# A change to a kernel

A Trainium2 kernel in Tile. Each change is traced through the code before it is run; then its result is given, and at the end why.

## The inputs

From the reference program:

~~~python
D_MODEL = 1024
BATCH = 1
SEQ = 1024
DEPTH = 1
N_ATT_HEADS = 8
HEAD_DIM = 64
ATT_WIDTH = N_ATT_HEADS * HEAD_DIM
Q_BLOCK = 128
CONV_WIDTH = 512
CONV_K = 3
N_GROUPS = 4
EXPERTS_PER_GROUP = 4
N_EXPERTS = N_GROUPS * EXPERTS_PER_GROUP
TOP_K_IN_GROUP = 2
D_EXPERT = 256
PLE_DIM = 256
EPS = 1e-6
NEG_INF = -1e30
PROJ_SIZES = (ATT_WIDTH, ATT_WIDTH, ATT_WIDTH, N_ATT_HEADS,
              CONV_WIDTH, CONV_WIDTH, CONV_WIDTH, D_MODEL, D_MODEL)
PROJ_WIDTH = 3 * ATT_WIDTH + N_ATT_HEADS + 3 * CONV_WIDTH + 2 * D_MODEL
kernel_name = "hybrid_fox_shortconv_hmoe_block"
_drawn_inputs = setup_inputs
def setup_inputs(seed: int = 0) -> dict:
    key = jax.random.key(seed)
    ks = jax.random.split(key, 24)
    L, D = DEPTH, D_MODEL
    f32 = jnp.float32
    def nrm(k, shape, scale):
        return jax.random.normal(k, shape, f32) * scale
    def gain(k, shape):
        return 1.0 + 0.05 * jax.random.normal(k, shape, f32)
    return {
        "x": nrm(ks[0], (BATCH, SEQ, D), 1.0),
        "p": nrm(ks[1], (DEPTH, BATCH, SEQ, PLE_DIM), 1.0),
        "attn_norm_g": gain(ks[2], (L, D)),
        "w_in": nrm(ks[3], (L, D, PROJ_WIDTH), D ** -0.5),
        "b_f": 1.0 + 3.0 * jax.random.uniform(ks[4], (L, N_ATT_HEADS), f32),
        "q_norm_g": gain(ks[5], (L, HEAD_DIM)),
        "k_norm_g": gain(ks[6], (L, HEAD_DIM)),
        "conv_w": nrm(ks[7], (L, CONV_K, CONV_WIDTH), CONV_K ** -0.5),
        "w_out_att": nrm(ks[8], (L, ATT_WIDTH, D), ATT_WIDTH ** -0.5),
        "w_out_conv": nrm(ks[9], (L, CONV_WIDTH, D), CONV_WIDTH ** -0.5),
        "w_o": nrm(ks[10], (L, D, D), D ** -0.5),
        "ffn_norm_g": gain(ks[11], (L, D)),
        "w_rg": nrm(ks[12], (L, D, N_GROUPS), D ** -0.5),
        "b_rg": nrm(ks[13], (L, N_GROUPS), 0.01),
        "w_re": nrm(ks[14], (L, D, N_EXPERTS), D ** -0.5),
        "b_re": nrm(ks[15], (L, N_EXPERTS), 0.01),
        "w_gate": nrm(ks[16], (L, N_EXPERTS, D, D_EXPERT), D ** -0.5),
        "w_up": nrm(ks[17], (L, N_EXPERTS, D, D_EXPERT), D ** -0.5),
        "w_down": nrm(ks[18], (L, N_EXPERTS, D_EXPERT, D), D_EXPERT ** -0.5),
        "ple_norm_g": gain(ks[19], (L, D)),
        "w_pg": nrm(ks[20], (L, D, D), D ** -0.5),
        "w_ple": nrm(ks[21], (L, PLE_DIM, D), PLE_DIM ** -0.5),
    }
def setup_inputs(seed=0):
    import zlib
    import numpy as np
    out = dict(_drawn_inputs(seed))
    spreads = {}
    factors = {'q_norm_g': 4.421, 'k_norm_g': 4.69, 'b_rg': 7.815, 'b_re': 7.338, 'ple_norm_g': 6.962}
    for name, (base, spread) in spreads.items():
        noise = np.random.default_rng([zlib.crc32(name.encode()), seed]).standard_normal(out[name].shape)
        drawn = base * np.exp(spread * noise) if base else spread * noise
        out[name] = __import__('jax').numpy.asarray(drawn.astype(out[name].dtype))
    for name, factor in factors.items():
        out[name] = (out[name] * factor).astype(out[name].dtype)
    return out
~~~

## The kernel

This version passes the check below. Parts that the changes do not touch are left out, as marked.

~~~python
from contextlib import ExitStack
import concourse.bass as bass
import concourse.tile as tile
from concourse import mybir
from concourse.bass import ds
from concourse._compat import with_exitstack
F32 = mybir.dt.float32
F32R = mybir.dt.float32r
BF = mybir.dt.bfloat16
FP16 = mybir.dt.float16
I32 = mybir.dt.int32
AF = mybir.ActivationFunctionType
ALU = mybir.AluOpType
AX = mybir.AxisListType
PSUM = bass.MemoryType.PSUM
S = 1024
D = 1024
NT = 8
H = 8
DH = 64
PAIRS = 4
E = 16
C = 176
EPS = 1e-6
EARLY = [26, 27, 28, 29, 30, 31, 31, 31]
WARM = 60
LOOK = 300
GPOOL = [3, 4, 5, 6, 7]
XGB = 4
POB = 4
NEG = -1e30
@with_exitstack
def trunk_layer(ctx: ExitStack, tc: tile.TileContext, x, wq0, wq, wc, wgb, wga, wA, wB, wo, wr,
                we, wpg, wple, pT, vecs, gains, out, dbg=None):
    nc = tc.nc
    dbg = dbg or {}
    def dump(name, ap, dst=None):
        if name in dbg:
            nc.sync.dma_start(dbg[name] if dst is None else dst(dbg[name]), ap)
    def f(ap):
        return ap.bitcast(F32)
    def pool(stack, name, bufs=1, **kw):
        return stack.enter_context(tc.tile_pool(name=name, bufs=bufs, reuse_waits="tile", **kw))
    const = pool(ctx, "const")
    ps = pool(ctx, "ps", space=PSUM)
    yatt = tc.dram_tile([4, 128, S], F32, name="yatt")
    sga_d = tc.dram_tile([8, 128, S], F32, name="sga")
    cgb_d = tc.dram_tile([8, 128, S], F32, name="cgb")
    h2_d = tc.dram_tile([S, D], F32, name="h2d")
    mark_d = tc.dram_tile([1, 1], F32, name="mark")
    pl_d = tc.dram_tile([S, D], F32, name="pld")
    JB = C // 128
    Y_d = tc.dram_tile([E * C, D], F32, name="Yd")
    Yo_d = tc.dram_tile([(8 - JB) * E * 128, D], F32, name="Yod")
    brow = [tc.dram_tile([8, 256 * (s + 1)], F32, name=f"brow{s}") for s in range(4)]
    vt = const.tile([128, 48], F32, name="vt")
    nc.sync.dma_start(vt, vecs)
    gq = const.tile([128, 1], F32, name="gq")
    nc.vector.tensor_scalar(gq, vt[:, 0:1], DH ** -0.5, None, op0=ALU.mult)
    gk = vt[:, 1:2]
    identF = const.tile([128, 128], F32, name="identF")
    nc.gpsimd.memset(identF, 1.0)
    nc.gpsimd.affine_select(identF, identF, pattern=[[1, 128]], compare_op=ALU.is_equal, fill=0.0,
                            base=0, channel_multiplier=-1)
    identB = const.tile([128, 128], BF, name="identB")
# ... lines 66 to 68 left out
    maskB = const.tile([128, 128], BF, name="maskB")
# ... lines 70 to 72 left out
    mh = const.tile([128, 1], F32, name="mh")
    nc.vector.memset(mh, -0.5)
    def rsqrt(dst, src, n, parts, bias=EPS):
        nc.vector.tensor_scalar(dst, src, 1.0 / n, bias, op0=ALU.mult, op1=ALU.add)
        nc.gpsimd.tensor_tensor(dst, dst, mh.to_broadcast(parts), op=ALU.pow)
    def split(hi, lo, src, lo_eng=None):
        nc.scalar.activation(hi, src, AF.Copy)
        (lo_eng or nc.vector).tensor_tensor(lo, src, f(hi), op=ALU.subtract)
    def mm3(acc, whi, wlo, xhi, xlo, k, nk):
        nc.tensor.matmul(acc, lhsT=whi, rhs=xhi, start=k == 0, stop=False)
        nc.tensor.matmul(acc, lhsT=whi, rhs=xlo, start=False, stop=False)
        nc.tensor.matmul(acc, lhsT=wlo, rhs=xhi, start=False, stop=k == nk - 1)
    def bank(tag, bufs):
        return ps.tile([128, 512], F32, name=tag, tag=tag, bufs=bufs)
    def acc_bank():
        return bank("acc", 2)
    def tr_bank():
        return bank("tr", 2)
    def s_bank():
        return bank("s", 3)
    def o_bank():
        return bank("o", 1)
    def row_norm(work, xt, gb, ht, xg=None):
        junk = [s_bank(), s_bank()]
        ss = work.tile([128, 4], F32, name="rn_ss", bufs=2)
        for i in range(2):
            nc.scalar.activation(junk[i], xt[:, i * 512:(i + 1) * 512], AF.Square,
                                 accum_out=ss[:, i:i + 1])
        nc.vector.tensor_tensor(ss[:, 2:3], ss[:, 0:1], ss[:, 1:2], op=ALU.add)
        rsqrt(ss[:, 3:4], ss[:, 2:3], D, [128, 1])
        if gb is None:
            nc.scalar.activation(ht, xt if xg is None else xg, AF.Copy, scale=ss[:, 3:4])
        else:
            nc.vector.scalar_tensor_tensor(ht, xt, ss[:, 3:4], gb, op0=ALU.mult, op1=ALU.mult)
        return ss[:, 3:4]
    def transpose_split(src, hi, lo):
        for g in range(2):
            tr = tr_bank()
            for c in range(4):
                nc.tensor.transpose(tr[:, c * 128:(c + 1) * 128],
                                    src[:, (4 * g + c) * 128:(4 * g + c + 1) * 128], identF)
            t3 = tr.rearrange("p (c t) -> p c t", c=4)
            split(hi[:, 4 * g:4 * g + 4], lo[:, 4 * g:4 * g + 4], t3)
    hstack = ExitStack()
    hp = pool(hstack, "hT")
    hTh = hp.tile([128, 8, S], F32R, name="hTh")
    hTl = hp.tile([128, 8, S], F32R, name="hTl")
    astack = ExitStack()
    ap_ = pool(astack, "att", side="right")
    gA = ap_.tile([128, D], F32, name="base", bufs=3)
    ones8 = ap_.tile([8, 512], F32, name="ones8")
    nc.vector.memset(ones8, 1.0)
    cs = ap_.tile([8, S], F32, name="cs")
    def tokens_load(t):
        xt = ap_.tile([128, D], F32, name="P", bufs=5)
        nc.sync.dma_start(xt, x[t * 128:(t + 1) * 128, :])
        return xt
    def tokens_in(t, xt=None):
        if xt is None:
            xt = tokens_load(t)
        if t in GPOOL:
            nc.gpsimd.tensor_tensor(xg := ap_.tile([128, D], F32, name="base", bufs=3), xt, gA, op=ALU.mult)
            row_norm(ap_, xt, None, xg, xg)
            xt = xg
        else:
            row_norm(ap_, xt, gA, xt)
        dump("h", xt, lambda d: d[t * 128:(t + 1) * 128, :])
        transpose_split(xt, hTh[:, :, t * 128:(t + 1) * 128], hTl[:, :, t * 128:(t + 1) * 128])
    def wq_raw(p, k):
        raw = ap_.tile([128, 392], F32, name="wraw", bufs=3)
        if p == 0:
            nc.sync.dma_start(raw, wq0[:, k, :])
        else:
            nc.sync.dma_start(raw[:, :384], wq[p - 1, :, k, :])
        return raw
    def load_wq(p, raws=None):
        w = 392 if p == 0 else 384
        ws = []
        for k in range(8):
# ... lines 152 to 155 left out
            wh = ap_.tile([128, 392], F32R, name="wqh", bufs=9)
            wl = ap_.tile([128, 392], F32R, name="wql", bufs=9)
# ... lines 158 to 160 left out
    def project(p, t, w, ws, V, fz):
# ... lines 162 to 169 left out
        sq = ap_.tile([128, 256], F32, name="sq", bufs=2)
        nc.scalar.activation(sq, acc[:, :256], AF.Square)
        ss = ap_.tile([128, 8], F32, name="ss", bufs=2)
        nc.vector.tensor_reduce(ss[:, 0:4], sq.rearrange("p (h d) -> p h d", h=4), axis=AX.X, op=ALU.add)
        rsqrt(ss[:, 4:8], ss[:, 0:4], DH, [128, 4])
        qn = ap_.tile([128, 4, 2, DH], F32, name="qn", bufs=2)
        nc.vector.tensor_tensor(
            qn, acc[:, :256].rearrange("p (h d) -> p h d", h=4)[:, :, None, :].to_broadcast([128, 4, 2, DH]),
            ss[:, 4:8][:, :, None, None].to_broadcast([128, 4, 2, DH]), op=ALU.mult)
        vv = acc[:, 256:384].rearrange("p (h d) -> p h d", h=2)
        nc.scalar.activation(V[:, :, t, 0:DH], vv, AF.Copy)
        nc.vector.tensor_tensor(V[:, :, t, DH:], vv, f(V[:, :, t, 0:DH]), op=ALU.subtract)
        if p == 0:
            nc.scalar.activation(fz[:, t % 4, :], acc[:, 384:392], AF.Copy)
        return qn
    def finish(p, t, qn, Qh, Ql, K):
        i = t % 2
        tok = slice(t * 128, (t + 1) * 128)
        tr = tr_bank()
        for n in range(4):
            nc.tensor.transpose(tr[:, n * 128:(n + 1) * 128], qn[:, n].rearrange("p a d -> p (a d)"), identF)
        t4 = tr.rearrange("p (n t) -> p n t", n=4)
        q = slice(i * 128, (i + 1) * 128)
        nc.scalar.activation(Qh[:, :, q], t4[:, 0:2], AF.Copy, scale=gq)
        nc.vector.scalar_tensor_tensor(Ql[:, :, q], t4[:, 0:2], gq, f(Qh[:, :, q]),
                                       op0=ALU.mult, op1=ALU.subtract)
        nc.scalar.activation(K[:, :, tok], t4[:, 2:4], AF.Copy, scale=gk)
        nc.vector.scalar_tensor_tensor(K[64:128, :, tok], t4[64:128, 2:4], gk[64:128], f(K[64:128, :, tok]),
                                       op0=ALU.mult, op1=ALU.subtract)
    def forget(hf, fz):
        tmp = ap_.tile([128, 4, 512], F32, name="K", bufs=2)
        z, e, L, u = [tmp[:8, i] for i in range(4)]
        tr = tr_bank()
        for i in range(4):
            nc.tensor.transpose(tr[:8, i * 128:(i + 1) * 128], fz[:, i, :], identF)
        nc.vector.tensor_scalar(z, tr[:8], vt[:8, 34:35], None, op0=ALU.add)
        nc.vector.scalar_tensor_tensor(e, z, -1.0, z, op0=ALU.mult, op1=ALU.min)
        nc.scalar.activation(e, e, AF.Exp)
        nc.vector.tensor_scalar(u, e, 1.0, -1.0, op0=ALU.add, op1=ALU.add)
        nc.scalar.activation(L, e, AF.Ln, bias=1.0)
        nc.vector.tensor_tensor(e, e, u, op=ALU.subtract)
        nc.scalar.activation(u, L, AF.Exp, scale=-1.0)
        nc.vector.tensor_tensor(e, e, u, op=ALU.mult)
        nc.vector.tensor_tensor(L, L, e, op=ALU.add)
        nc.vector.scalar_tensor_tensor(L, z, 0.0, L, op0=ALU.min, op1=ALU.subtract)
        c0 = hf * 512
        nc.vector.tensor_tensor_scan(cs[:, c0:c0 + 512], ones8, L,
                                     0.0 if hf == 0 else cs[:, c0 - 1:c0], op0=ALU.mult, op1=ALU.add)
        rows = ap_.tile([128, 2, S], F32, name="V", bufs=2)
        for i, s in enumerate((2 * hf, 2 * hf + 1)):
            n = 256 * (s + 1)
            nc.gpsimd.tensor_scalar(rows[:8, i, :n], cs[:, :n], -1.0, cs[:, 256 * s:256 * s + 1],
                                    op0=ALU.mult, op1=ALU.add)
            nc.scalar.dma_start(brow[s], rows[:8, i, :n])
    def attend_s(p, s, hd, Qh, Ql, K):
        n = 256 * (s + 1)
        base = ap_.tile([128, S], F32, name="base", bufs=3)
        nc.sync.dma_start(base[:, :n], brow[s][2 * p + hd:2 * p + hd + 1, :].to_broadcast([128, n]))
        P = []
        for i in range(2):
            qt = 2 * s + i
            nk = (qt + 1) * 128
            pt = ap_.tile([128, S], F32, name="P", bufs=5)
            st = ap_.tile([128, 8], F32, name="st", bufs=4)
            q = slice(i * 128, (i + 1) * 128)
            nch = 0
            for c0 in range(0, n, 512):
                cw = min(512, n - c0)
                valid = min(cw, nk - c0)
                sb = s_bank()
                diag = c0 <= qt * 128 < c0 + cw
# ... lines 241 to 259 left out
    def attend_v(p, s, hd, P, V):
        ob = o_bank()
        for g in range(s + 1):
# ... lines 263 to 270 left out
            ph = ap_.tile([128, 2, 256], F32R, name="ph", bufs=3)
            pl = ap_.tile([128, 2, 256], F32R, name="pl", bufs=3)
# ... lines 273 to 284 left out
        yl = ap_.tile([128, 256], F32, name="yl", bufs=1)
        y = ap_.tile([64, 256], F32, name="yo", bufs=2)
# ... lines 287 to 293 left out
    LEAD = 7
    def block_in(m):
        p, t = blocks[m]
        if t == 0:
            W8[p] = load_wq(p, raw0 if p == 0 else None)
            st8["K", p] = ap_.tile([128, 2, S], F32R, name="K", bufs=2)
            st8["V", p] = ap_.tile([128, 2, 8, 128], F32R, name="V", bufs=2)
        if t % 2 == 0:
            s = t // 2
            st8["Q", p, s] = (ap_.tile([128, 2, 256], F32R, name="Qh", bufs=4),
                              ap_.tile([128, 2, 256], F32R, name="Ql", bufs=4))
            if p == 0 and s % 2 == 0:
                st8["f", s // 2] = ap_.tile([128, 4, 8], F32, name="fz", bufs=2)
        st8["qn", m] = project(p, t, *W8[p], st8["V", p], st8.get(("f", t // 4)))
    def block_out(m):
        p, t = blocks[m]
        finish(p, t, st8.pop(("qn", m)), *st8["Q", p, t // 2], st8["K", p])
        if p == 0 and t % 4 == 3:
            forget(t // 4, st8["f", t // 4])
    def scores(n):
        p, s, hd = units[n]
        st8["P", n] = attend_s(p, s, hd, *st8["Q", p, s], st8["K", p])
    def values(n):
        p, s, hd = units[n]
        attend_v(p, s, hd, st8.pop(("P", n)), st8["V", p])
    def early_gate(j):
        ws = []
        for k0 in range(0, 8, 3):
            kn = min(3, 8 - k0)
            raw = ap_.tile([128, 392], F32, name="wraw", bufs=3)
            nc.sync.dma_start(raw[:, :kn * 128], wga[j][:, k0 * 128:(k0 + kn) * 128])
            wh = ap_.tile([128, 392], F32R, name="wqh", bufs=9)
            wl = ap_.tile([128, 392], F32R, name="wql", bufs=9)
            split(wh[:, :kn * 128], wl[:, :kn * 128], raw[:, :kn * 128], nc.gpsimd)
            ws += [(wh[:, i * 128:(i + 1) * 128], wl[:, i * 128:(i + 1) * 128]) for i in range(kn)]
        sg = ap_.tile([128, S], F32, name="K", bufs=2)
# ... lines 330 to 370 left out
    yh = yp.tile([128, 4, S], F32R, name="yh")
    yl_ = yp.tile([128, 4, S], F32R, name="yl")
    cstack = ExitStack()
    cp = pool(cstack, "conv", side="right")
    def wpiece(pl_, src, kn, bufs, rawbufs):
        raw = pl_.tile([128, 1024], F32, name="wraw", bufs=rawbufs)
        nc.sync.dma_start(raw, src)
        wh = pl_.tile([128, 1024], F32R, name="wh", bufs=bufs)
        wl = pl_.tile([128, 1024], F32R, name="wl", bufs=bufs)
        split(wh, wl, raw)
        return (wh.rearrange("p (k m) -> p k m", k=kn), wl.rearrange("p (k m) -> p k m", k=kn))
    def feat_mm(wp, h):
        acc = acc_bank()
        for k in range(8):
            mm3(acc, wp[0][:, k], wp[1][:, k], hTh[:, k, h * 512:(h + 1) * 512],
                hTl[:, k, h * 512:(h + 1) * 512], k, 8)
        return acc
    wC = wpiece(cp, wc[0, 0], 8, 4, 3)
    bmh = cp.tile([128, 4, S], F32R, name="bmh")
    bml = cp.tile([128, 4, S], F32R, name="bml")
    sgs = [cp.tile([128, S], F32, name="sg", bufs=2)]
    for j in range(4):
# ... lines 393 to 396 left out
        Ct = cp.tile([128, S], F32, name="Ct", bufs=1)
        cu = cp.tile([128, S + 2], F32, name="cu", bufs=2)
        tt = cp.tile([128, S], F32, name="tt", bufs=2)
# ... lines 400 to 418 left out
    for j in range(8):
# ... lines 420 to 422 left out
        sg = sgs.pop() if sgs else cp.tile([128, S], F32, name="sg", bufs=2)
# ... lines 424 to 433 left out
    for p in range(4):
        yr = cp.tile([128, 1024], F32, name="wraw", bufs=3)
# ... lines 436 to 441 left out
    mTh = mp.tile([128, 8, S], F32R, name="mTh")
    mTl = mp.tile([128, 8, S], F32R, name="mTl")
# ... lines 444 to 446 left out
    late = [ep.tile([128, S], F32, name=n) for n in ("ga1", "gb1")]
    late += [ep.tile([128, S], F32R, name=n) for n in ("wh1", "wl1")]
    def gates_in(j):
        g = [late[i] if j == 1 else ep.tile([128, S], F32, name=f"g{'ab'[i]}{j % 2}") for i in range(2)]
        for t, d in zip(g, (sga_d, cgb_d)):
            nc.sync.dma_start(t, d[j])
        nc.scalar.activation(g[0], g[0], AF.Sigmoid)
        return g
    def wA_in(i):
        raw = ep.tile([128, 1024], F32, name="wraw")
        nc.sync.dma_start(raw, wA[i])
        wh, wl = late[2:] if i == 1 else [ep.tile([128, 1024], F32R, name=f"w{c}{i % 2}") for c in "hl"]
        split(wh, wl, raw)
        return [w.rearrange("p (k m) -> p k m", k=4) for w in (wh, wl)]
    with tc.high_priority(offset=LOOK):
        wAp = wA_in(0)
        gates = gates_in(0)
    for j in range(8):
# ... lines 465 to 468 left out
        for h in range(2):
# ... lines 470 to 474 left out
            nc.gpsimd.tensor_tensor(ga[:, hs], ga[:, hs], gb[:, hs], op=ALU.add)
            split(mTh[:, j, hs], mTl[:, j, hs], ga[:, hs])
    estack.close()
    ystack.close()
    xp = pool(ctx, "x2", side="right")
    x2 = xp.tile([128, NT, D], F32, name="x2")
    lg = xp.tile([128, NT, 20], F32, name="lg")
    for t in range(NT):
        nc.sync.dma_start(x2[:, t], x[t * 128:(t + 1) * 128, :])
    plep = pool(ctx, "ple", side="right")
    wpl = plep.tile([128, 2, D], F32, name="wpl")
    gp = pool(ctx, "route", side="right")
    rstack = ExitStack()
    rt = pool(rstack, "rt", side="right")
    pstack = ExitStack()
    plp0 = pool(pstack, "ple0", side="right")
    pTs = [pl_.tile([128, 2, 512], F32, name=f"pT{h}") for h, pl_ in enumerate((plp0, plep))]
    fstack = ExitStack()
    fp = pool(fstack, "fw", side="right")
    wrt = fp.tile([128, 8, 20], F32, name="wrt")
    nc.sync.dma_start(wrt, wr)
    nc.vector.tensor_tensor(wrt, wrt, vt[:, 40:48, None].to_broadcast([128, 8, 20]), op=ALU.mult)
    wos = []
    for k in range(8):
        raw = wp_.tile([128, D], F32, name="woraw", bufs=1)
        nc.sync.dma_start(raw, wo[:, k, :])
        wh = wp_.tile([128, D], F32R, name="woh", bufs=8)
        wl = wp_.tile([128, D], F32R, name="wol", bufs=8)
        split(wh, wl, raw)
        wos.append((wh, wl))
    def out_proj(t, h):
        tok = slice(t * 128, (t + 1) * 128)
        hs = slice(h * 512, (h + 1) * 512)
        a = acc_bank()
        for k in range(8):
            wh, wl = wos[k]
            nc.tensor.matmul(a, lhsT=mTh[:, k, tok], rhs=wh[:, hs], start=k == 0, stop=False)
            nc.tensor.matmul(a, lhsT=mTl[:, k, tok], rhs=wh[:, hs], start=False, stop=False)
            nc.tensor.matmul(a, lhsT=mTh[:, k, tok], rhs=wl[:, hs], start=False, stop=k == 7)
        nc.vector.tensor_tensor(x2[:, t, hs], a, x2[:, t, hs], op=ALU.add)
    def norm2(t):
        h2 = fp.tile([128, D], F32, name="h2", bufs=2)
        rs = row_norm(fp, x2[:, t], None, h2)
        nc.scalar.dma_start(h2_d[t * 128:(t + 1) * 128, :], h2)
        return rs
    def x2_t(t, g):
        xT = fp.tile([128, 4, 128], F32, name="x2T", bufs=2)
        tr = tr_bank()
        for c in range(4):
            nc.tensor.transpose(tr[:, c * 128:(c + 1) * 128], x2[:, t, (4 * g + c) * 128:(4 * g + c + 1) * 128], identF)
        if g:
            nc.vector.tensor_copy(xT.rearrange("p c t -> p (c t)"), tr)
        else:
            nc.scalar.activation(xT.rearrange("p c t -> p (c t)"), tr, AF.Copy)
        return xT
    def router_mm(t, xT, rs):
        rb = o_bank()
        for k in range(8):
            nc.tensor.matmul(rb[:, :20], lhsT=xT[k // 4][:, k % 4], rhs=wrt[:, k], start=k == 0, stop=k == 7)
        nc.vector.scalar_tensor_tensor(lg[:, t], rb[:, :20], rs, vt[:, 14:34], op0=ALU.mult, op1=ALU.add)
    def gt(name, shape, dt=F32):
        return gp.tile([128] + shape, dt, name=name)
    def bc(ap, shape):
        return ap.to_broadcast([128] + shape)
    V_ = nc.vector
    desc = gt("desc", [4])
# ... lines 541 to 558 left out
    slot = gt("slot", [2, NT])
    loc = gt("loc", [2, NT])
    loci = gt("loci", [2, NT], I32)
    NM = 16 * -(-C // 128)
    toki = gt("toki", [NM], I32)
    seen = gt("seen", [E], BF)
    CUT = 6
# ... lines 566 to 571 left out
    def slot_table(tb, new, n, a, b, last):
        w = b - a
        for c in range(2):
            for t in range(w):
                A = new([128], FP16)
                B = new([n], FP16)
                V_.tensor_scalar(A, lane, jlo[:, c, a + t:a + t + 1], None, op0=ALU.is_equal)
                V_.tensor_scalar(B, lane[:, :n], slot[:, c, a + t:a + t + 1], tokid[:, a + t:a + t + 1],
                                 op0=ALU.is_equal, op1=ALU.mult)
                nc.tensor.matmul(tb[:, :n], lhsT=A, rhs=B, start=c == 0 and t == 0 and a == 0,
                                 stop=last and c == 1 and t == w - 1)
    def place(ts, hi):
        V_.scalar_tensor_tensor(jlo[:, :, ts], hi, -128.0, rank[:, :, ts], op0=ALU.mult, op1=ALU.add)
        V_.scalar_tensor_tensor(slot[:, :, ts], hi, float(E), eid[:, :, ts], op0=ALU.mult, op1=ALU.add)
    def route(a, b, tb):
        n = b - a
        ts = slice(a, b)
        def tmp(name, shape, dt=F32):
            return rt.tile([128] + shape, dt, name=f"{name}{a}")
        x = lg[:, ts].rearrange("p t (s e) -> p (t s) e", e=4)
        G = tmp("G", [5 * n, 4, 4], BF)
        Q = tmp("Q", [5 * n, 4, 4], BF)
        xj, xi = bc(x[:, :, None, :], [5 * n, 4, 4]), bc(x[:, :, :, None], [5 * n, 4, 4])
        V_.tensor_tensor(Q, xj, xi, op=ALU.is_equal)
        V_.tensor_tensor(G, xj, xi, op=ALU.is_gt)
        V_.tensor_tensor(Q, Q, bc(low[:, None], [5 * n, 4, 4]), op=ALU.mult)
        V_.tensor_tensor(G, G, Q, op=ALU.add)
        cr = tmp("cr", [5 * n * 4])
        V_.tensor_reduce(cr, G.rearrange("p s i j -> p (s i) j"), axis=AX.X, op=ALU.add)
        R = tmp("R", [2, n, 5, 4], BF)
        V_.tensor_tensor(R.rearrange("p c t s e -> p c (t s e)"), bc(cr[:, None], [2, 20 * n]),
                         bc(both[:, :, None], [2, 20 * n]), op=ALU.is_equal)
        OH = tmp("OH", [2, n, 4, 4], BF)
# ... lines 605 to 633 left out
        slot_table(tb, lambda sh, dt: rt.tile([128] + sh, dt, name=f"oh{sh[0]}", bufs=4), NM,
# ... lines 635 to 664 left out
    for t in range(NT):
        out_proj(t, 0)
        if t:
            xT = [x2_t(t - 1, g) for g in range(2)]
        out_proj(t, 1)
        if t:
            router_mm(t - 1, xT, rs)
        rs = norm2(t)
        if t == 4:
            nc.sync.dma_start(wpl, wple)
            for h in range(2):
                nc.sync.dma_start(pTs[h], pT[:, :, h * 512:(h + 1) * 512])
        if t == CUT:
            gates1 = route(0, CUT, tb)
    with tc.high_priority():
        router_mm(NT - 1, [x2_t(NT - 1, g) for g in range(2)], rs)
        route2 = route(CUT, NT, tb)
        V_.tensor_copy(toki, tb[:, :NM])
    gates1()
    route2()
    dump("x2", x2, lambda d: d.rearrange("(t p) d -> p t d", p=128))
    dump("lg", lg)
    fstack.close()
    mstack.close()
    wq_ = pool(ctx, "wring")
    def wring(src):
        raw = wq_.tile([128, 1024], F32, name="wraw", bufs=2)
        nc.sync.dma_start(raw, src)
        wh = wq_.tile([128, 1024], F32R, name="wh", bufs=10)
        wl = wq_.tile([128, 1024], F32R, name="wl", bufs=10)
        split(wh, wl, raw)
        return wh, wl
    dump("toki", toki)
    dump("loci", loci)
# ... lines 699 to 703 left out
    cT = o_bank()
    nc.tensor.transpose(cT[:1, :128], cnt[:, 0:1], identF)
    cnt1 = gp.tile([1, 4], F32, name="cnt1")
    V_.tensor_reduce(cnt1[:, 0:1], cT[:1, :128], axis=AX.X, op=ALU.max)
    over = gp.tile([1, 1], I32, name="over")
    V_.tensor_scalar(over, cnt1[:, 0:1], float(C), None, op0=ALU.is_ge)
    def ple(t, po_pool):
        po = po_pool.tile([128, D], F32, name="po", bufs=POB if t < 4 else 2)
        for h in range(2):
            hs = slice(h * 512, (h + 1) * 512)
            a = acc_bank()
            for k in range(2):
                nc.tensor.matmul(a, lhsT=pTs[t // 4][:, k, (t % 4) * 128:(t % 4 + 1) * 128], rhs=wpl[:, k, hs],
                                 start=k == 0, stop=k == 1)
            if h or t < 4:
                nc.scalar.activation(po[:, hs], a, AF.Copy)
            else:
                V_.tensor_copy(po[:, hs], a)
        nc.scalar.dma_start(pl_d[t * 128:(t + 1) * 128, :], po)
    pop = pool(pstack, "po", side="right")
    for t in range(4):
        ple(t, pop)
    pstack.close()
    rstack.close()
    xstack = ExitStack()
    xq = pool(xstack, "moe", side="right")
    def wraw(src):
        raw = xq.tile([128, 1024], F32, name="wgu", bufs=5)
        nc.sync.dma_start(raw, src)
        return raw
    def expert_in(n, idx):
        tiles = [(0, 128)] if n <= 128 else [(0, 128), (128, n - 128)]
        xg = []
        for b, (o, r) in enumerate(tiles):
            xt = xq.tile([128, D], F32, name="xg", bufs=XGB)
            nc.gpsimd.indirect_dma_start(out=xt[:r], out_offset=None, in_=h2_d,
                                         in_offset=bass.IndirectOffsetOnAxis(ap=idx[b][:r], axis=0))
            xg.append(xt)
        return tiles, xg
    def expert_t(n, tiles, xg):
        xT = xq.tile([128, 8, C], F32, name="xT", bufs=2)
        for g in range(4):
            tr = tr_bank()
            t3 = tr.rearrange("p (c t) -> p c t", c=2)
            for c in range(2):
                d = 2 * g + c
                for b, (o, r) in enumerate(tiles):
                    nc.tensor.transpose(t3[:, c, o:o + r], xg[b][:r, d * 128:(d + 1) * 128], identF[:r, :r])
            if g % 2:
                for d in range(2 * g, 2 * g + 2):
                    nc.scalar.activation(xT[:, d, :n], t3[:, d % 2, :n], AF.Copy, scale=vt[:, 40 + d:41 + d])
            else:
                V_.tensor_tensor(xT[:, 2 * g:2 * g + 2, :n], t3[:, :, :n],
                                 bc(vt[:, 40 + 2 * g:42 + 2 * g, None], [2, n]), op=ALU.mult)
        return xT
    def expert_hid(n, xT, src, raws=None):
        hid = []
        for ft in range(2):
            ab = []
            for u in range(2):
                w = (raws.pop(0) if raws else wraw(src(2 * ft + u))).rearrange("p (k m) -> p k m", k=8)
                a = acc_bank() if u == 0 else bank("s", 3)
                for k in range(8):
                    nc.tensor.matmul(a[:, :n], lhsT=w[:, k], rhs=xT[:, k, :n], start=k == 0, stop=k == 7)
                ab.append(a)
            sg = xq.tile([128, C], F32, name="sg", bufs=2)
            nc.scalar.activation(sg[:, :n], ab[0][:, :n], AF.Sigmoid)
            V_.tensor_tensor(sg[:, :n], ab[0][:, :n], sg[:, :n], op=ALU.mult)
            V_.tensor_tensor(sg[:, :n], ab[1][:, :n], sg[:, :n], op=ALU.mult)
            hh = xq.tile([128, C], F32R, name="hh", bufs=4)
            hl = xq.tile([128, C], F32R, name="hl", bufs=4)
            split(hh[:, :n], hl[:, :n], sg[:, :n])
            hid.append((hh, hl))
        return hid
    def expert_out(tiles, hid, src, ydst, anchor=None):
        with ExitStack() as held:
            if anchor is not None:
                held.enter_context(tc.issue_after(anchor))
            wd = [wring(src(4)), wring(src(5))]
        for b, (o, r) in enumerate(tiles):
            yt = xq.tile([128, D], F32, name="yt", bufs=2)
            for h in range(2):
                hs = slice(h * 512, (h + 1) * 512)
                a = bank("s", 3)
                for k in range(2):
                    hh, hl = hid[k]
                    wh, wl = wd[k]
                    nc.tensor.matmul(a[:r], lhsT=hh[:, o:o + r], rhs=wh[:, hs], start=k == 0, stop=False)
                    nc.tensor.matmul(a[:r], lhsT=hl[:, o:o + r], rhs=wh[:, hs], start=False, stop=False)
                    nc.tensor.matmul(a[:r], lhsT=hh[:, o:o + r], rhs=wl[:, hs], start=False, stop=k == 1)
                if h:
                    nc.scalar.activation(yt[:r, hs], a[:r], AF.Copy)
                else:
                    V_.tensor_copy(yt[:r, hs], a[:r])
            nc.scalar.dma_start(ydst(b, r), yt[:r])
    def idx_of(e):
        return [toki[:, e:e + 1], toki[:, E + e:E + e + 1]]
    raws = [wraw(we[0, :, i * 1024:(i + 1) * 1024]) for i in range(4)]
    xin = {e: expert_in(C, idx_of(e)) for e in range(2)}
    mark = nc.sync.dma_start(mark_d, xin[0][1][1][0:1, 0:1])
    xTs = {0: expert_t(C, *xin[0])}
    wps = []
    for e in range(E):
        def src(i):
            return we[e, :, i * 1024:(i + 1) * 1024]
        if e >= E - 4:
            wps += [wring(wpg[:, k, :]) for k in range(2 * (e - E + 4), 2 * (e - E + 5))]
        if e + 2 < E:
            xin[e + 2] = expert_in(C, idx_of(e + 2))
        hid = expert_hid(C, xTs.pop(e), src, raws)
        if e + 1 < E:
            xTs[e + 1] = expert_t(C, *xin[e + 1])
        expert_out(xin.pop(e)[0], hid, src, lambda b, r: Y_d[e * C + b * 128:e * C + b * 128 + r, :],
                   mark.ins if e < 5 else None)
    ov = nc.values_load(over[0:1, 0:1], min_val=0, max_val=1,
                        skip_runtime_bounds_check_because="a comparison gives 0 or 1")
    with tc.If(ov > 0):
        tball = xq.tile([128, 128], I32, name="tball")
        thr = xq.tile([128, 7], F32, name="thr")
        nc.gpsimd.iota(thr, pattern=[[128, 7]], base=128, channel_multiplier=0, allow_small_or_imprecise_dtypes=True)
        cmp = xq.tile([128, 2 * NT, 7], F32, name="cmp")
        V_.tensor_tensor(cmp, bc(rank.rearrange("p c t -> p (c t)")[:, :, None], [2 * NT, 7]),
                         bc(thr[:, None, :], [2 * NT, 7]), op=ALU.is_ge)
        jhi = xq.tile([128, 2, NT], F32, name="jhi")
        V_.tensor_reduce(jhi.rearrange("p c t -> p (c t)"), cmp, axis=AX.X, op=ALU.add)
        place(slice(0, NT), jhi)
        tb2 = bank("s", 3)
        slot_table(tb2, lambda sh, dt: xq.tile([128] + sh, dt, name="xg", bufs=XGB), 128, 0, NT, True)
        V_.tensor_copy(tball, tb2[:, :128])
        with tc.For_i(JB * E, 8 * E, E) as jb:
            with tc.For_i(0, E) as ev:
                ix = xq.tile([128, 1], I32, name="ix")
                V_.tensor_copy(ix, tball[:, ds(jb + ev, 1)])
                def src(i):
                    return we[ds(ev, 1), :, i * 1024:(i + 1) * 1024].rearrange("a p m -> (a p) m")
                tl, xg = expert_in(128, [ix])
                hid = expert_hid(128, expert_t(128, tl, xg), src)
                expert_out(tl, hid, src, lambda b, r: Yo_d[ds((jb + ev - JB * E) * 128, 128), :])
        ro = xq.tile([128, 2, NT], F32, name="ro")
        go = xq.tile([128, 2, NT], F32, name="go")
        lo_ = xq.tile([128, 2, NT], I32, name="lo_")
        V_.scalar_tensor_tensor(go, rank, float(C), gate.rearrange("p t c -> p c t"), op0=ALU.is_ge, op1=ALU.mult)
        V_.tensor_scalar(ro, jhi, float(JB), float(-JB), op0=ALU.max, op1=ALU.add)
        V_.scalar_tensor_tensor(ro, ro, float(E), eid, op0=ALU.mult, op1=ALU.add)
        V_.scalar_tensor_tensor(ro, ro, 128.0, jlo, op0=ALU.mult, op1=ALU.add)
        V_.tensor_copy(lo_, ro)
        for t in range(NT):
            for c in range(2):
                yg = xq.tile([128, D], F32, name="xg", bufs=XGB)
                nc.gpsimd.indirect_dma_start(out=yg, out_offset=None, in_=Yo_d,
                                             in_offset=bass.IndirectOffsetOnAxis(ap=lo_[:, c, t:t + 1], axis=0))
                V_.scalar_tensor_tensor(x2[:, t], yg, go[:, c, t:t + 1], x2[:, t], op0=ALU.mult, op1=ALU.add)
    xstack.close()
    ip = pool(ctx, "fin", side="right")
    gP = ip.tile([128, D], F32, name="gP")
    nc.sync.dma_start(gP, gains[2:3, :].to_broadcast([128, D]))
    def mix(t):
        for c in range(2):
            yg = ip.tile([128, D], F32, name="yg", bufs=4)
            nc.gpsimd.indirect_dma_start(out=yg, out_offset=None, in_=Y_d,
                                         in_offset=bass.IndirectOffsetOnAxis(ap=loci[:, c, t:t + 1], axis=0))
            V_.scalar_tensor_tensor(x2[:, t], yg, gate_m[:, c, t:t + 1], x2[:, t], op0=ALU.mult, op1=ALU.add)
        h3 = ip.tile([128, D], F32, name="h3", bufs=2)
        row_norm(ip, x2[:, t], gP, h3)
        h3h = ip.tile([128, 8, 128], F32R, name="h3h", bufs=2)
        h3l = ip.tile([128, 8, 128], F32R, name="h3l", bufs=2)
        transpose_split(h3, h3h, h3l)
        return h3h, h3l
    def final(t, h3h, h3l):
        tok = slice(t * 128, (t + 1) * 128)
        plt = ip.tile([128, D], F32, name="plt", bufs=2)
        nc.sync.dma_start(plt, pl_d[tok, :])
        ot = ip.tile([128, D], F32, name="ot", bufs=2)
        for h in range(2):
            hs = slice(h * 512, (h + 1) * 512)
            a = acc_bank()
            for k in range(8):
                wh, wl = wps[k]
                nc.tensor.matmul(a, lhsT=h3h[:, k], rhs=wh[:, hs], start=k == 0, stop=False)
                nc.tensor.matmul(a, lhsT=h3l[:, k], rhs=wh[:, hs], start=False, stop=False)
                nc.tensor.matmul(a, lhsT=h3h[:, k], rhs=wl[:, hs], start=False, stop=k == 7)
            nc.scalar.activation(ot[:, hs], a, AF.Sigmoid)
            V_.tensor_tensor(ot[:, hs], ot[:, hs], plt[:, hs], op=ALU.mult)
            V_.tensor_tensor(ot[:, hs], ot[:, hs], x2[:, t, hs], op=ALU.add)
        nc.scalar.dma_start(out[0, tok, :], ot)
    with tc.high_priority():
        hs_ = mix(0)
    for t in range(4, NT):
        ple(t, ip)
    for t in range(NT):
        nx = mix(t + 1) if t + 1 < NT else None
        final(t, *hs_)
        hs_ = nx
def layouts(i):
# ... lines 898 to 900 left out
    def kmaj(w):
        return w.reshape(w.shape[0] // 128, 128, w.shape[1]).transpose(1, 0, 2)
    w_in = kmaj(a["w_in"][0])
    q, k, v, fl, B_, C_, u_, ga, gb = np.split(w_in, [512, 1024, 1536, 1544, 2056, 2568, 3080, 4104], axis=2)
    def pair(p):
        s = slice(p * 128, (p + 1) * 128)
        return [q[:, :, s], k[:, :, s], v[:, :, s]]
    def chunks(w, n):
        m = w.shape[2] // n
        return np.stack([w[:, :, j * m:(j + 1) * m].reshape(128, -1) for j in range(n)])
    o = {}
    o["x"] = a["x"][0]
    o["wq0"] = np.concatenate(pair(0) + [fl], axis=2)
    o["wq"] = np.stack([np.concatenate(pair(p), axis=2) for p in range(1, 4)])
    o["wc"] = np.stack([chunks(C_, 4), chunks(u_, 4), chunks(B_, 4)], axis=1)
    o["wgb"], o["wga"] = chunks(gb, 8), chunks(ga, 8)
    o["wA"], o["wB"] = chunks(kmaj(a["w_out_att"][0]), 4), chunks(kmaj(a["w_out_conv"][0]), 4)
    o["wo"] = kmaj(a["w_o"][0])
    o["wr"] = np.concatenate([kmaj(a["w_rg"][0]), kmaj(a["w_re"][0])], axis=2)
    ex = []
    for e in range(16):
        g, u = kmaj(a["w_gate"][0, e]), kmaj(a["w_up"][0, e])
        d = kmaj(a["w_down"][0, e])
        ex.append(np.concatenate([z[:, :, s].reshape(128, -1) for s in (slice(0, 128), slice(128, 256))
                                  for z in (g, u)] + [d[:, 0], d[:, 1]], axis=1))
    o["we"] = np.stack(ex)
    o["wpg"], o["wple"] = kmaj(a["w_pg"][0]), kmaj(a["w_ple"][0])
    o["pT"] = kmaj(a["p"][0, 0].T)
    vecs = np.zeros((128, 48), np.float32)
    vecs[:, 0] = np.tile(a["q_norm_g"][0], 2)
    vecs[:, 1] = np.tile(a["k_norm_g"][0], 2)
    for j in range(4):
        for t in range(3):
            vecs[:, 2 + 3 * j + t] = a["conv_w"][0, t, j * 128:(j + 1) * 128]
    vecs[:, 14:18] = a["b_rg"][0][None]
    vecs[:, 18:34] = a["b_re"][0][None]
    vecs[:8, 34] = a["b_f"][0]
    vecs[:, 40:48] = a["ffn_norm_g"][0].reshape(8, 128).T
    o["vecs"] = vecs
    o["gains"] = np.stack([a["attn_norm_g"][0], a["ffn_norm_g"][0], a["ple_norm_g"][0]])
    return {n: ac(z) for n, z in o.items()}
_ORDER = ["x", "wq0", "wq", "wc", "wgb", "wga", "wA", "wB", "wo", "wr", "we", "wpg", "wple", "pT", "vecs", "gains"]
def kernel(**inputs):
    import concourse.bacc as _bacc
    import concourse.tile as _tile
    from concourse import mybir as _mybir
    from concourse.bass_utils import run_bass_kernel_spmd as _run
    nc = _bacc.Bacc("TRN2", target_bir_lowering=False, num_devices=1)
    arrays, args = {}, []
    laid = layouts(inputs)
    for name in _ORDER:
        a = laid[name]
        arrays[f"in_{name}_dram"] = a
        args.append(nc.dram_tensor(f"in_{name}_dram", a.shape, _mybir.dt.from_np(a.dtype), kind="ExternalInput").ap())
    args.append(nc.dram_tensor("out_0_dram", (1, 1024, 1024), _mybir.dt.float32, kind="ExternalOutput").ap())
    with _tile.TileContext(nc) as tc:
        trunk_layer(tc, *args)
    r = _run(nc, [arrays], core_ids=[0])
    return r.results[0]["out_0_dram"]
~~~

## The check

Each version is built for the chip and then run in the instruction-level simulator with its race detector on. The run must end, and the outputs must be finite and agree with the reference within bounds. A version can fail by a data race, a semaphore race, a deadlock, NaN or inf, wrong values, a read of memory that it has not written, or a refusal by the build. The simulator fills memory that was never written with NaN and refuses most reads of bytes that still belong to an earlier tile. Tile gives a tile its slot at its first write; tiles of one tag take their slots in the order in which the code first writes them, while other ready work may be reordered; a deadlock over slots is found when the kernel is built.

## Change 1, to the kernel above

~~~diff
--- before.py
+++ after.py
@@ -23,8 +23,11 @@
 C = 176
 EPS = 1e-6
 EARLY = [26, 27, 28, 29, 30, 31, 31, 31]
-WARM = 60
+WARM = 30
 LOOK = 300
+RAWB = 4
+RING = 10
+PAD = 192
 GPOOL = [3, 4, 5, 6, 7]
 XGB = 4
 POB = 4
@@ -53,7 +56,7 @@
     Y_d = tc.dram_tile([E * C, D], F32, name="Yd")
     Yo_d = tc.dram_tile([(8 - JB) * E * 128, D], F32, name="Yod")
     brow = [tc.dram_tile([8, 256 * (s + 1)], F32, name=f"brow{s}") for s in range(4)]
-    vt = const.tile([128, 48], F32, name="vt")
+    vt = const.tile([128, 56], F32, name="vt")
     nc.sync.dma_start(vt, vecs)
     gq = const.tile([128, 1], F32, name="gq")
     nc.vector.tensor_scalar(gq, vt[:, 0:1], DH ** -0.5, None, op0=ALU.mult)
@@ -197,23 +200,23 @@
         nc.vector.scalar_tensor_tensor(K[64:128, :, tok], t4[64:128, 2:4], gk[64:128], f(K[64:128, :, tok]),
                                        op0=ALU.mult, op1=ALU.subtract)
     def forget(hf, fz):
-        tmp = ap_.tile([128, 4, 512], F32, name="K", bufs=2)
-        z, e, L, u = [tmp[:8, i] for i in range(4)]
+        tmp = ap_.tile([128, 5, 4, 8], F32, name="ft", bufs=1)
+        z, e, L, u, w = [tmp[:, i] for i in range(5)]
+        nc.vector.tensor_tensor(z, fz, vt[:, None, 48:56].to_broadcast([128, 4, 8]), op=ALU.add)
+        nc.vector.scalar_tensor_tensor(e, z, -1.0, z, op0=ALU.mult, op1=ALU.min)
+        nc.scalar.activation(e, e, AF.Exp)
+        nc.scalar.activation(L, e, AF.Ln, bias=1.0)
+        nc.vector.tensor_scalar(w, e, 1.0, None, op0=ALU.add)
+        nc.vector.scalar_tensor_tensor(u, w, -1.0, e, op0=ALU.add, op1=ALU.subtract)
+        nc.vector.reciprocal(w, w)
+        nc.vector.tensor_tensor(u, u, w, op=ALU.mult)
+        nc.vector.tensor_tensor(L, L, u, op=ALU.subtract)
+        nc.vector.scalar_tensor_tensor(L, z, 0.0, L, op0=ALU.min, op1=ALU.subtract)
         tr = tr_bank()
         for i in range(4):
-            nc.tensor.transpose(tr[:8, i * 128:(i + 1) * 128], fz[:, i, :], identF)
-        nc.vector.tensor_scalar(z, tr[:8], vt[:8, 34:35], None, op0=ALU.add)
-        nc.vector.scalar_tensor_tensor(e, z, -1.0, z, op0=ALU.mult, op1=ALU.min)
-        nc.scalar.activation(e, e, AF.Exp)
-        nc.vector.tensor_scalar(u, e, 1.0, -1.0, op0=ALU.add, op1=ALU.add)
-        nc.scalar.activation(L, e, AF.Ln, bias=1.0)
-        nc.vector.tensor_tensor(e, e, u, op=ALU.subtract)
-        nc.scalar.activation(u, L, AF.Exp, scale=-1.0)
-        nc.vector.tensor_tensor(e, e, u, op=ALU.mult)
-        nc.vector.tensor_tensor(L, L, e, op=ALU.add)
-        nc.vector.scalar_tensor_tensor(L, z, 0.0, L, op0=ALU.min, op1=ALU.subtract)
+            nc.tensor.transpose(tr[:8, i * 128:(i + 1) * 128], L[:, i], identF)
         c0 = hf * 512
-        nc.vector.tensor_tensor_scan(cs[:, c0:c0 + 512], ones8, L,
+        nc.vector.tensor_tensor_scan(cs[:, c0:c0 + 512], ones8, tr[:8],
                                      0.0 if hf == 0 else cs[:, c0 - 1:c0], op0=ALU.mult, op1=ALU.add)
         rows = ap_.tile([128, 2, S], F32, name="V", bufs=2)
         for i, s in enumerate((2 * hf, 2 * hf + 1)):
@@ -491,6 +494,8 @@
     pTs = [pl_.tile([128, 2, 512], F32, name=f"pT{h}") for h, pl_ in enumerate((plp0, plep))]
     fstack = ExitStack()
     fp = pool(fstack, "fw", side="right")
+    gF = fp.tile([128, D], F32, name="gF")
+    nc.sync.dma_start(gF, gains[1:2, :].to_broadcast([128, D]))
     wrt = fp.tile([128, 8, 20], F32, name="wrt")
     nc.sync.dma_start(wrt, wr)
     nc.vector.tensor_tensor(wrt, wrt, vt[:, 40:48, None].to_broadcast([128, 8, 20]), op=ALU.mult)
@@ -514,7 +519,7 @@
         nc.vector.tensor_tensor(x2[:, t, hs], a, x2[:, t, hs], op=ALU.add)
     def norm2(t):
         h2 = fp.tile([128, D], F32, name="h2", bufs=2)
-        rs = row_norm(fp, x2[:, t], None, h2)
+        rs = row_norm(fp, x2[:, t], gF, h2)
         nc.scalar.dma_start(h2_d[t * 128:(t + 1) * 128, :], h2)
         return rs
     def x2_t(t, g):
@@ -687,12 +692,12 @@
     fstack.close()
     mstack.close()
     wq_ = pool(ctx, "wring")
-    def wring(src):
-        raw = wq_.tile([128, 1024], F32, name="wraw", bufs=2)
+    def wring(src, lo_eng=None):
+        raw = wq_.tile([128, 1024], F32, name="wraw", bufs=RAWB)
         nc.sync.dma_start(raw, src)
-        wh = wq_.tile([128, 1024], F32R, name="wh", bufs=10)
-        wl = wq_.tile([128, 1024], F32R, name="wl", bufs=10)
-        split(wh, wl, raw)
+        wh = wq_.tile([128, 1024], F32R, name="wh", bufs=RING)
+        wl = wq_.tile([128, 1024], F32R, name="wl", bufs=RING)
+        split(wh, wl, raw, lo_eng)
         return wh, wl
     dump("toki", toki)
     dump("loci", loci)
@@ -708,7 +713,7 @@
     over = gp.tile([1, 1], I32, name="over")
     V_.tensor_scalar(over, cnt1[:, 0:1], float(C), None, op0=ALU.is_ge)
     def ple(t, po_pool):
-        po = po_pool.tile([128, D], F32, name="po", bufs=POB if t < 4 else 2)
+        po = po_pool.tile([128, D], F32, name="ot", bufs=POB if t < 4 else 3)
         for h in range(2):
             hs = slice(h * 512, (h + 1) * 512)
             a = acc_bank()
@@ -727,10 +732,6 @@
     rstack.close()
     xstack = ExitStack()
     xq = pool(xstack, "moe", side="right")
-    def wraw(src):
-        raw = xq.tile([128, 1024], F32, name="wgu", bufs=5)
-        nc.sync.dma_start(raw, src)
-        return raw
     def expert_in(n, idx):
         tiles = [(0, 128)] if n <= 128 else [(0, 128), (128, n - 128)]
         xg = []
@@ -741,7 +742,8 @@
             xg.append(xt)
         return tiles, xg
     def expert_t(n, tiles, xg):
-        xT = xq.tile([128, 8, C], F32, name="xT", bufs=2)
+        xT = xq.tile([128, 8, PAD + C], F32R, name="xT", bufs=2)
+        nc.gpsimd.memset(f(xT[:, :, n:PAD]), 0.0)
         for g in range(4):
             tr = tr_bank()
             t3 = tr.rearrange("p (c t) -> p c t", c=2)
@@ -749,23 +751,30 @@
                 d = 2 * g + c
                 for b, (o, r) in enumerate(tiles):
                     nc.tensor.transpose(t3[:, c, o:o + r], xg[b][:r, d * 128:(d + 1) * 128], identF[:r, :r])
-            if g % 2:
-                for d in range(2 * g, 2 * g + 2):
-                    nc.scalar.activation(xT[:, d, :n], t3[:, d % 2, :n], AF.Copy, scale=vt[:, 40 + d:41 + d])
-            else:
-                V_.tensor_tensor(xT[:, 2 * g:2 * g + 2, :n], t3[:, :, :n],
-                                 bc(vt[:, 40 + 2 * g:42 + 2 * g, None], [2, n]), op=ALU.mult)
+            split(xT[:, 2 * g:2 * g + 2, :n], xT[:, 2 * g:2 * g + 2, PAD:PAD + n], t3[:, :, :n])
         return xT
-    def expert_hid(n, xT, src, raws=None):
+    def gate_up(src):
+        return [wring(src(i)) for i in range(4)].__getitem__
+    def expert_hid(n, xT, ws):
         hid = []
         for ft in range(2):
             ab = []
             for u in range(2):
-                w = (raws.pop(0) if raws else wraw(src(2 * ft + u))).rearrange("p (k m) -> p k m", k=8)
+                wh, wl = [w.rearrange("p (k m) -> p k m", k=8) for w in ws(2 * ft + u)]
                 a = acc_bank() if u == 0 else bank("s", 3)
                 for k in range(8):
-                    nc.tensor.matmul(a[:, :n], lhsT=w[:, k], rhs=xT[:, k, :n], start=k == 0, stop=k == 7)
-                ab.append(a)
+                    def full():
+                        nc.tensor.matmul(a[:, :PAD + n], lhsT=wh[:, k], rhs=xT[:, k, :PAD + n], start=k == 0,
+                                         stop=k == 7)
+                    if k < 7:
+                        full()
+                    nc.tensor.matmul(a[:, :PAD], lhsT=wl[:, k], rhs=xT[:, k, :PAD], start=False, stop=False)
+                    if k == 7:
+                        full()
+                lo = xq.tile([128, C], F32, name="lo", bufs=4)
+                nc.scalar.activation(lo[:, :n], a[:, PAD:PAD + n], AF.Copy)
+                V_.tensor_tensor(lo[:, :n], a[:, :n], lo[:, :n], op=ALU.add)
+                ab.append(lo)
             sg = xq.tile([128, C], F32, name="sg", bufs=2)
             nc.scalar.activation(sg[:, :n], ab[0][:, :n], AF.Sigmoid)
             V_.tensor_tensor(sg[:, :n], ab[0][:, :n], sg[:, :n], op=ALU.mult)
@@ -775,11 +784,8 @@
             split(hh[:, :n], hl[:, :n], sg[:, :n])
             hid.append((hh, hl))
         return hid
-    def expert_out(tiles, hid, src, ydst, anchor=None):
-        with ExitStack() as held:
-            if anchor is not None:
-                held.enter_context(tc.issue_after(anchor))
-            wd = [wring(src(4)), wring(src(5))]
+    def expert_out(tiles, hid, src, ydst):
+        wd = [wring(src(4), nc.gpsimd), wring(src(5), nc.gpsimd)]
         for b, (o, r) in enumerate(tiles):
             yt = xq.tile([128, D], F32, name="yt", bufs=2)
             for h in range(2):
@@ -798,23 +804,25 @@
             nc.scalar.dma_start(ydst(b, r), yt[:r])
     def idx_of(e):
         return [toki[:, e:e + 1], toki[:, E + e:E + e + 1]]
-    raws = [wraw(we[0, :, i * 1024:(i + 1) * 1024]) for i in range(4)]
+    def we_src(e):
+        return lambda i: we[e, :, i * 1024:(i + 1) * 1024]
+    ws = gate_up(we_src(0))
     xin = {e: expert_in(C, idx_of(e)) for e in range(2)}
     mark = nc.sync.dma_start(mark_d, xin[0][1][1][0:1, 0:1])
     xTs = {0: expert_t(C, *xin[0])}
-    wps = []
     for e in range(E):
-        def src(i):
-            return we[e, :, i * 1024:(i + 1) * 1024]
-        if e >= E - 4:
-            wps += [wring(wpg[:, k, :]) for k in range(2 * (e - E + 4), 2 * (e - E + 5))]
-        if e + 2 < E:
-            xin[e + 2] = expert_in(C, idx_of(e + 2))
-        hid = expert_hid(C, xTs.pop(e), src, raws)
-        if e + 1 < E:
-            xTs[e + 1] = expert_t(C, *xin[e + 1])
-        expert_out(xin.pop(e)[0], hid, src, lambda b, r: Y_d[e * C + b * 128:e * C + b * 128 + r, :],
-                   mark.ins if e < 5 else None)
+        with ExitStack() as held:
+            if e < 3:
+                held.enter_context(tc.issue_after(mark.ins))
+            if e:
+                ws = gate_up(we_src(e))
+            if e + 2 < E:
+                xin[e + 2] = expert_in(C, idx_of(e + 2))
+            hid = expert_hid(C, xTs.pop(e), ws)
+            if e + 1 < E:
+                xTs[e + 1] = expert_t(C, *xin[e + 1])
+            expert_out(xin.pop(e)[0], hid, we_src(e), lambda b, r: Y_d[e * C + b * 128:e * C + b * 128 + r, :])
+    wps = [wring(wpg[:, k, :]) for k in range(8)]
     ov = nc.values_load(over[0:1, 0:1], min_val=0, max_val=1,
                         skip_runtime_bounds_check_because="a comparison gives 0 or 1")
     with tc.If(ov > 0):
@@ -837,7 +845,7 @@
                 def src(i):
                     return we[ds(ev, 1), :, i * 1024:(i + 1) * 1024].rearrange("a p m -> (a p) m")
                 tl, xg = expert_in(128, [ix])
-                hid = expert_hid(128, expert_t(128, tl, xg), src)
+                hid = expert_hid(128, expert_t(128, tl, xg), lambda i: wring(src(i)))
                 expert_out(tl, hid, src, lambda b, r: Yo_d[ds((jb + ev - JB * E) * 128, 128), :])
         ro = xq.tile([128, 2, NT], F32, name="ro")
         go = xq.tile([128, 2, NT], F32, name="go")
@@ -873,7 +881,7 @@
         tok = slice(t * 128, (t + 1) * 128)
         plt = ip.tile([128, D], F32, name="plt", bufs=2)
         nc.sync.dma_start(plt, pl_d[tok, :])
-        ot = ip.tile([128, D], F32, name="ot", bufs=2)
+        ot = ip.tile([128, D], F32, name="ot", bufs=3)
         for h in range(2):
             hs = slice(h * 512, (h + 1) * 512)
             a = acc_bank()
@@ -926,7 +934,7 @@
     o["we"] = np.stack(ex)
     o["wpg"], o["wple"] = kmaj(a["w_pg"][0]), kmaj(a["w_ple"][0])
     o["pT"] = kmaj(a["p"][0, 0].T)
-    vecs = np.zeros((128, 48), np.float32)
+    vecs = np.zeros((128, 56), np.float32)
     vecs[:, 0] = np.tile(a["q_norm_g"][0], 2)
     vecs[:, 1] = np.tile(a["k_norm_g"][0], 2)
     for j in range(4):
@@ -934,7 +942,7 @@
             vecs[:, 2 + 3 * j + t] = a["conv_w"][0, t, j * 128:(j + 1) * 128]
     vecs[:, 14:18] = a["b_rg"][0][None]
     vecs[:, 18:34] = a["b_re"][0][None]
-    vecs[:8, 34] = a["b_f"][0]
+    vecs[:, 48:56] = a["b_f"][0][None]
     vecs[:, 40:48] = a["ffn_norm_g"][0].reshape(8, 128).T
     o["vecs"] = vecs
     o["gains"] = np.stack([a["attn_norm_g"][0], a["ffn_norm_g"][0], a["ple_norm_g"][0]])
~~~

### Trace

**1. The hunks, in order.**
- Constants: `WARM` 60→30 (its use is not printed); new `RAWB = 4`, `RING = 10`, `PAD = 192`.
- `vt` widens to 56 columns.
- `forget`: arithmetic moves before the transpose, into new tag `ft` [128,5,4,8]; the scan reads `tr[:8]` in PSUM.
- New `gF` in `fp`; `norm2` passes it to `row_norm`.
- `wring`: `wraw` 2→4 slots, `wh`/`wl` stay at 10, optional `lo_eng`.
- `ple`: tag `po`→`ot`, 3 slots for t ≥ 4.
- `wraw()` and tag `wgu` removed.
- `expert_t`: `xT` becomes F32R [128,8,368], with a GpSimd memset and `split`; the gain is dropped.
- `gate_up`, `expert_hid`: weights come through `wring`; two matmuls per k; new tag `lo`.
- `expert_out`: GpSimd low half, anchor removed.
- Expert loop: `issue_after` wraps the body for e < 3; `wps` is loaded after the loop.
- Overflow branch: gate/up weights come through `wring`.
- `final`: `ot` gets 3 slots.
- `layouts`: `vecs` has 56 columns, `b_f` in 48:56.

**2. `forget`, values.** `fz[:, t % 4, :]` is written for all four blocks before `forget` runs at `t % 4 == 3`. `vt[:, 48:56]` holds `b_f` on every partition, matching the head axis of `fz`. `e = exp(-|z|)`, `w = fl(1+e)`, `u = ((w-1) - e)/w`, `L = ln(w) - u`. The old code added `(e - (w-1))·exp(-L)`, the same correction. Each of `z, e, L, w, u` is written before its first read. The four transposes fill `tr[:8, 0:512]`, exactly what the scan reads. The scan has one PSUM tensor input, with `ones8` and the `cs` scalar both at partition 0 in SBUF. `ft` with one slot is released after the last transpose of call 0, before call 1 needs it. Column 34 is now unset; no printed line reads it.

**3. The FFN gain.** Is it applied once on each path? `h2` now carries `gF`, and `expert_t` drops `vt[:, 40:48]`. The router uses raw `x2`, `wrt` scaled by the gain, and `rs`, which `row_norm` still returns. Each path has the gain once. `gF` adds 4 KiB to `fp`; that phase's total cannot be formed from the printed lines.

**4. Packed matmul.** With n = 176, `xT[:, k]` holds hi in 0:176, zeros in 176:192, lo in 192:368, so every column read by `:PAD + n` has a writer. 368 fp32 columns fit one bank. At k = 0 `full()` has `start=True` and writes columns 0:368; the `wl` matmul then accumulates on 0:192. At k = 7 the `wl` matmul comes first and `full()` closes the group. Columns 0:176 hold wh·xh + wl·xh, columns 192:368 hold wh·xl. The `lo` copy and add sum them with one PSUM input each; both touch bank `a` from two engines, but the add reads `lo` and so follows the copy. With n = 128 the memset covers 128:192 and the width is 320. The memset writes an F32 view of bytes that a float32r matmul reads; the Trainium skill does not say whether the build accepts that, so it stays a risk.

**5. `lo`, `xT`, `ot` slots.** `lo` takes 4 tiles per expert against 4 slots, each released after the `sg` products. `xT` has at most experts e and e+1 live, with 2 slots. In `ip`, `ple` and `final` both ask for tag `ot` with 3 slots and equal shape; the four `ple` tiles are released by their own stores.

**6. Ring in the main loop.** Each expert takes 6 tiles per tag, indices 6e…6e+5. e = 0 uses 0–5. e = 1 uses 6–11, where 10 and 11 wait for 0 and 1, whose readers are the gate matmuls of expert 0, earlier in the code. e = 15 uses 90–95. Every wait points back in program order. `issue_after(mark.ins)` holds sync-queue DMAs behind `mark`, which needs only the gather of expert 0 and free `xg` slots. The four weight loads ahead of it do not depend on it. No cycle arises here.

**7. Ring at the overflow branch.** `wps` takes indices 96–103 and is read only in `final`, after the `If`. So 8 of 10 slots of `wh` and of `wl` are pinned across the branch, leaving 2. The old code also pinned 8 and used 2 inside (`wd`). Inside, the new code takes 4 gate/up tiles and 2 down tiles. `ws` is `lambda i: wring(src(i))`, called inside the `u` loop, so the loads are lazy:
- Tile A (ft 0, u 0) takes free slot 1 and tile B takes free slot 2.
- Tile C waits for A, whose readers are its own 16 matmuls; those need `xT` and an `acc` bank only.
- Tile D waits for B in the same way, with an `s` bank.
- `wd[0]` waits for C and `wd[1]` for D; both are live together in 2 slots.

Could an engine queue block a release? The split of C on ScalarE waits for the matmuls on A, which need earlier ScalarE work only (the splits of A and `xT`). The `wd[0]` copy waits for C's matmuls, which come earlier in the code. At most two tiles are ever needed together, so the suspected slot deadlock closes on the lazy lambda.

**8. SBUF in the expert phase (KiB per partition).** `wring`: 16 + 80 = 96 (was 88). `moe`: `xg` 16, `xT` 2 × 11776 B = 23, `lo` 2.75, `sg` 1.4, `hh`/`hl` 5.5, `yt` 8, branch tiles about 1.3, so about 58 (was about 63, with `wgu` 20 and `xT` 11). `x2` 32.7, `ple` 12, `const` and `route` a few. The sum is about 203–204 plus unprinted tiles, and the growth is about 3. The Trainium skill, "SBUF — State Buffer", gives about 208 usable. In bytes: 98304 + (16384 + 23552 + 2816 + 1408 + 5632 + 8192 + about 1300) + 33408 + 12288 + about 2000 ≈ 205300, against about 212992; the unprinted `const` and `route` tiles have about 7 KiB of room.

**9. SBUF elsewhere.** Final phase: 96 + 32.7 + 12 + `fin` (4 + 16 + 8 + 16 + 8 + 12 = 64) = 204.7. Before, it was 88 + 44.7 + 68 (`po` 8, `ot` 8) = 200.7. In bytes: 98304 + 33408 + 12288 + 65536 + 64 = 209600, leaving about 3400 for `const` (about 1300 printed) and `route` (about 500 printed, the rest left out). It fits narrowly on the printed lines. While `pstack` and `rstack` are open: 96 + 44.7 + 4 + 16 + `rt`, which leaves ample room.

**10. Engine legality.** The GpSimd low half in `expert_out` reads `raw` and `wh` and writes `wl`, all in SBUF. In `expert_t` the source is PSUM and `lo_eng` defaults to VectorE. The subtract reads `hi`, so it follows the ScalarE copy out of the same bank.

**11. Weighing.** No printed line forces a fault. The remaining risks, in order, are a refusal for space in the final phase (about 1.6 KiB of margin before unprinted tiles), a refusal over the F32 memset into the F32R `xT`, and a slot deadlock in the branch. The riskiest new access is the ring inside the `If` with 2 free slots, closed by `lambda i: wring(src(i))`. The forecast is a pass.

Verdict before the run: it passes the check (chance of passing: 62 in 100).

### Result

The version deadlocked.

~~~text
DeadlockException: Deadlock detected!
Tile wh_11260 (needed by I-11114, BassTileConditionalBlock from kernel.py::828) is waiting for a slot of tag 'wh' (without tag= or offset=, a tile's tag is its name) of pool 'wring' (bufs=10); only 8 of that tag's slots are held (by wh_11061, wh_11067, wh_11073, wh_11079, wh_11085, wh_11091, wh_11097, wh_11103), but this control-flow block can't start until as many are free as its body uses.
If the tiles on a line above must be live at the same time, raise bufs= for their tag or give some of them another tag.
  line 964, in kernel: with _tile.TileContext(nc) as tc:
~~~

## Trying a fix

The message says that the control-flow block needs a slot of tag `wh` in pool `wring` (bufs=10), while 8 are held, and that it cannot start until as many are free as its body uses. The 8 holders are the tiles of `wps`, loaded before `tc.If(ov > 0)` and read only in `final` after it. The changed line `lambda i: wring(src(i))` raises the body's use from 2 tiles (`wd`) to 6, against 2 free. Taking them lazily does not help, because the count is settled before the block starts. The same holds for `wl`; `wraw` has no holders. One repair is to stop `wps` holding slots across the branch. Loading it after the branch costs no space; raising RING to 14 would add 32 KiB.

~~~diff
--- before.py
+++ after.py
@@ -823,5 +823,4 @@
                 xTs[e + 1] = expert_t(C, *xin[e + 1])
             expert_out(xin.pop(e)[0], hid, we_src(e), lambda b, r: Y_d[e * C + b * 128:e * C + b * 128 + r, :])
-    wps = [wring(wpg[:, k, :]) for k in range(8)]
     ov = nc.values_load(over[0:1, 0:1], min_val=0, max_val=1,
                         skip_runtime_bounds_check_because="a comparison gives 0 or 1")
@@ -862,4 +861,5 @@
                                              in_offset=bass.IndirectOffsetOnAxis(ap=lo_[:, c, t:t + 1], axis=0))
                 V_.scalar_tensor_tensor(x2[:, t], yg, go[:, c, t:t + 1], x2[:, t], op0=ALU.mult, op1=ALU.add)
+    wps = [wring(wpg[:, k, :]) for k in range(8)]
     xstack.close()
     ip = pool(ctx, "fin", side="right")
~~~

All experts' ring tiles are released before the branch, so its body finds 10 free slots of `wh` and `wl` for 6 tiles. After it, `wps` takes 8 and nothing later asks `wring` for more. Sizes do not change. The hidden risks are those already present: the final phase's narrow space, and the F32 memset into the F32R `xT`, which the build may still refuse. A pass is more likely than not. Chance of passing: 77 in 100.

The patched version passed the check.

The run confirms that moving all of `wps` behind the branch clears the deadlock for this check; the patched version was not run on a chip. Together the two runs show that 2 free slots are too few and 10 are enough; they do not test whether the body really needs 6. The patch cures the fault; the `wpg` loads and their splits now come after the branch. Restoring `wgu` for the body's gate and up weights would also lower its ring use, but undo part of the change.

## Why change 1 failed

The deciding rule comes from the message: a control-flow block cannot start until as many slots of a tag are free as its body uses. Tiles whose readers depend on what the block writes, as the readers of `wps` in `final` depend on `x2`, cannot be released to let it start.

The original kernel also pinned eight slots across the branch, but its body took only the two `wd` tiles from this ring; gate and up weights used tag `wgu`. The two free slots covered that demand exactly.

On a chip. The build stops while the instructions are being ordered, so no program exists and nothing reaches a chip.

The trace in hindsight. Step 7 found the place and counted 8 pinned, 2 free and 6 taken, then closed wrongly: "At most two tiles are ever needed together, so the suspected slot deadlock closes on the lazy lambda." It assumed without checking that a block can start with fewer free slots than its body uses and then reuse them one by one, as in straight-line code. The original kernel gave no evidence for that, because its demand on `wh` equalled the free count. Step 11 repeated the error and ranked the deadlock last.

In step 6, tile 1 is read by the up matmuls, not the gate matmuls; the conclusion stands. The byte sums of steps 8 and 9 recount correctly, to about 205300 and to 209600. The KiB sum of step 8 does not agree with them: 205300 bytes are about 200.5 KiB, not 203–204. The patched version keeps the memset into `xT` and the same final-phase tiles, so neither was a fault for this check; that settles nothing about the chip.

To carry over. When a change adds `tile()` calls of a tag inside a `tc.If` body while tiles of that tag stay live across the block, compare the slots that the held tiles leave free with the slots that the body uses. The number of the body's tiles of that tag, but never more than `bufs`, is a safe count of those slots. The body may write more tiles than `bufs`: this branch writes far more than four tiles of tag `xg` against `XGB = 4`, none is held across it, and the patched version passes. The least number that must be live at once inside the body, here two, is not a safe count.
